# A change to a kernel

A Trainium2 kernel in raw Bass. Each change is traced through the code before it is run; then its result is given, and at the end why.

## The inputs

From the reference program:

~~~python
D_MODEL = 1024
BATCH = 1
SEQ = 256
DEPTH = 2
N_MIXERS = 2
N_CONV_LAYERS = (DEPTH + 1) // 2
N_MLA_LAYERS = DEPTH // 2
N_DENSE_LAYERS = (DEPTH + 1) // 2
N_MOE_LAYERS = DEPTH // 2
CONV_WIDTH = 3
N_HEADS = 8
QK_NOPE_DIM = 128
QK_ROPE_DIM = 64
QK_HEAD_DIM = QK_NOPE_DIM + QK_ROPE_DIM
V_HEAD_DIM = 128
Q_LORA_RANK = 384
KV_LORA_RANK = 256
ROPE_THETA = 10000.0
Q_BLOCK = 128
D_FF_DENSE = 2816
N_EXPERTS = 8
TOP_K = 2
D_FF_EXPERT = 2048
EPS = 1e-6
N_A_LAYERS = (DEPTH + N_MIXERS - 1) // N_MIXERS
N_B_LAYERS = DEPTH // N_MIXERS
ATTN_HEAD_DIM = 128
ATTN_HEADS = D_MODEL // ATTN_HEAD_DIM
MOBA_BLOCK = 256
MOBA_TOPK = 3
Q_CHUNK = 128
SSM_EXPAND = 2
SSM_D_INNER = SSM_EXPAND * D_MODEL
SSM_HEAD_DIM = 64
SSM_HEADS = SSM_D_INNER // SSM_HEAD_DIM
SSM_GROUPS = 8
SSM_HEADS_PER_GROUP = SSM_HEADS // SSM_GROUPS
SSM_STATE = 128
SSM_CONV = 4
SSM_CHUNK = 128
SSM_CONV_DIM = SSM_D_INNER + 2 * SSM_GROUPS * SSM_STATE
D_FF = 2816
_drawn_inputs = setup_inputs
def setup_inputs(seed=0):
    out = dict(first_inputs(seed))
    for name, value in second_inputs(seed + 1).items():
        if name != "x":
            out[name + "_2"] = value
    return out
def setup_inputs(seed=0):
    import zlib
    import numpy as np
    out = dict(_drawn_inputs(seed))
    spreads = {}
    factors = {'mla_q_a_norm': 8.0,
     'mla_kv_a_norm': 5.093,
     'mla_q_norm': 8.0,
     'mla_k_norm': 6.369,
     'attn_q_norm_2': 5.921,
     'attn_k_norm_2': 6.226,
     'ssm_conv_b_2': 3.164,
     'ffn2_norm_2': 5.463,
     'ssm_d_2': 2.784,
     'ssm_norm_2': 10.627}
    for name, (base, spread) in spreads.items():
        noise = np.random.default_rng([zlib.crc32(name.encode()), seed]).standard_normal(out[name].shape)
        drawn = base * np.exp(spread * noise) if base else spread * noise
        out[name] = __import__('jax').numpy.asarray(drawn.astype(out[name].dtype))
    for name, factor in factors.items():
        out[name] = (out[name] * factor).astype(out[name].dtype)
    return out
~~~

## The kernel

This version passes the check below. Parts that the changes do not touch are left out, as marked.

~~~python
import numpy as np
import concourse.bass as bass
from concourse import mybir
from concourse.alu_op_type import AluOpType as ALU
from contextlib import ExitStack
F32 = mybir.dt.float32
F32R = mybir.dt.float32r
I32 = mybir.dt.int32
ACT = mybir.ActivationFunctionType
AX = mybir.AxisListType
P = 128
SEQ = 256
NT = SEQ // P
D = 1024
KT = D // P
RAW = 6
SPLIT = 3
SLAB = 2048
EPS = 1e-6
# ... lines 20 to 22 left out
FC = 256
HEADS = 8
QK_NOPE, QK_ROPE = 128, 64
# ... lines 26 to 28 left out
HEAD = 128
THETA = 10000.0
D_INNER = 2048
SSM_HEADS = 32
SSM_HEAD = 64
GROUPS = 8
PER_GROUP = SSM_HEADS // GROUPS
# ... lines 36 to 42 stand in the diff
    with ctx:
        def sb(name, shape, dt=F32):
            return ctx.enter_context(nc.sbuf_tensor(name, shape, dt))
        def sem(name):
            return ctx.enter_context(nc.semaphore(name))
        raw = sb("raw", [P, RAW, SLAB])
        whi = sb("whi", [P, SPLIT, SLAB], F32R)
        wlo = sb("wlo", [P, SPLIT, SLAB], F32R)
# ... lines 51 to 53 left out
        slab_used = sem("slab_used")
        x = sb("x", [P, NT, D])
        actA_hi = sb("actA_hi", [P, KT, SEQ], F32R)
        actA_lo = sb("actA_lo", [P, KT, SEQ], F32R)
        actB_hi = sb("actB_hi", [P, KT, SEQ], F32R)
        actB_lo = sb("actB_lo", [P, KT, SEQ], F32R)
        hT_hi = sb("hT_hi", [P, 2 * SEQ], F32R)
        hT_lo = sb("hT_lo", [P, 2 * SEQ], F32R)
        h_tok = sb("h_tok", [P, NT, FC])
        silu_g = sb("silu_g", [P, NT, FC])
# ... lines 64 to 66 left out
        ident = sb("ident", [P, P])
# ... lines 68 to 71 left out
        n_rstd = sb("n_rstd", [P, 10, NT])
        n_half = sb("n_half", [P, 64])
        aux = sb("aux", [P, 1408])
        gains = aux[:, 0:640]
        rope_cos = aux[:, 640:832].rearrange("p (t n) -> p t n", t=NT)
        rope_sin = aux[:, 832:1024].rearrange("p (t n) -> p t n", t=NT)
        mask = aux[:, 1024:1408]
        aux2 = sb("aux2", [P, 512])
        ident_r = sb("ident_r", [P, P], F32R)
        later_r = sb("later_r", [P, P], F32R)
# ... lines 82 to 85 left out
        qk_ss = sb("qk_ss", [P, 2, 16])
        qk_rstd = sb("qk_rstd", [P, 2, 16])
        lat_ss = sb("lat_ss", [P, 2, NT])
        lat_rstd = sb("lat_rstd", [P, 2, NT])
        s_max = sb("s_max", [P, HEADS, NT])
        s_neg = sb("s_neg", [P, HEADS, NT])
        s_sum = sb("s_sum", [P, HEADS, NT])
        s_inv = sb("s_inv", [P, HEADS, NT])
        acc = ctx.enter_context(nc.psum_tensor("acc", [P, 4, 512], F32))
        gu = ctx.enter_context(nc.psum_tensor("gu", [P, 2, 512], F32))
        tp = ctx.enter_context(nc.psum_tensor("tp", [P, 2, 512], F32))
        banks6 = [acc[:, 0], acc[:, 1], acc[:, 2], acc[:, 3], gu[:, 0], gu[:, 1]]
        x_loaded = sem("x_loaded")
        gains_loaded = sem("gains_loaded")
# ... lines 100 to 102 left out
        tables_ready = sem("tables_ready")
# ... lines 104 to 111 left out
        x_ready = sem("x_ready")
        acc_half = sem("acc_half")
        norm_sum = sem("norm_sum")
        norm_rstd = sem("norm_rstd")
# ... lines 116 to 123 left out
        V_MIX, V_FFN, V_CONV, V_QA, V_KVA = (0, 0), (0, 16), (0, 32), (0, 56), (0, 59)
# ... lines 125 to 132 left out
        class Stage:
            def __init__(self, kind, kw):
# ... lines 135 to 140 left out
                self.n, self.sems, self.mem, self.parts = kw.get("n"), kw.get("sems"), kw.get("mem"), kw.get("parts")
                self.Dh, self.half, self.rope0 = kw.get("Dh"), kw.get("half"), kw.get("rope0")
                self.angle0, self.gain0 = kw.get("angle0"), kw.get("gain0")
# ... lines 144 to 150 stand in the diff
            f = Stage(kind, kw)
            for k, n in zip(("slab", "tp", "hi", "x", "chunk", "norm"), (slabs, tp, hi, x, chunk, norm)):
                count[k] += n
            stages.append(f)
        def ffn_stage(C, scale, experts=1, gates=None):
# ... lines 156 to 162 left out
        def out_stage(act, ready):
            stage("out", slabs=4, x=2, act=act, ready=ready)
        def attention_sems(n):
            return {k: sem(f"{k}{n}") for k in ("qk_square", "qk_sum", "qk_scaled", "qk_root", "qk_done", "head_T", "head_q",
                                                "head_k", "head_scores", "head_masked", "head_max", "head_exp", "head_p",
                                                "head_pT", "head_pcopy", "head_o", "head_ohi", "head_olo")}
        def attention_stage(n, **kw):
            f_sems = attention_sems(n)
            stage("attention", n=n, sems=f_sems, **kw)
            return f_sems
        conv_lo = sem("conv_lo")
        A, B = (actA_hi, actA_lo), (actB_hi, actB_lo)
# ... lines 175 to 178 left out
        def latent_mixer():
            norm_stage((V_MIX, 8))
            stage("mla_down", slabs=4, tp=3, hi=3)
            stage("mla_up", slabs=7)
            q = attention_stage(1, Dh=QK_NOPE + QK_ROPE, half=QK_ROPE // 2, rope0=QK_NOPE, angle0=0, gain0=0,
                                parts=[(0, QK_NOPE), (QK_NOPE, QK_ROPE)], mem=mla_mem)
# ... lines 185 to 194 stand in the diff
            ffn_stage(F_EXPERT // FC, None, EXPERTS, gates)
        def state_space_mixer():
# ... lines 197 to 203 left out
        def area(at, n):
            return big[:, at:at + n]
        mla_dn = area(0, NT * DOWN).rearrange("p (t n) -> p t n", t=NT)
        mla_qk = [area(1408 + 3072 * w, 3072).rearrange("p (t h n) -> p t h n", t=NT, h=HEADS) for w in range(2)]
        mla_v = area(7552, 2048).rearrange("p (t n) -> p t n", t=NT)
        mla_mem = dict(qk=mla_qk, v=mla_v, s=area(9600, 3072), pT=area(1408, 3072),
# ... lines 210 to 220 stand in the diff
                latent_mixer,
                experts_mixture,
# ... lines 223 to 231 left out
        for f, after in zip(stages, stages[1:]):
            if after.kind == "attention":
                f.attention = after
        for before, f, after in zip([None] + stages[:-1], stages, stages[1:] + [None]):
# ... lines 236 to 243 stand in the diff
        vT = big[:, 0:2 * (SEQ + 2)].rearrange("p (b n) -> p b n", b=2)
        cT = big[:, 600:600 + 512]
# ... lines 246 to 252 left out
        def small(n, at=0):
            return silu_g[:, :, :].rearrange("p t n -> p (t n)")[:, at:at + n]
        def small2(n, at=0):
# ... lines 256 to 302 left out
        sd_cb, sd_seg, sd_cbe, sd_exp, sd_x, sd_m, sd_y, sd_st, sd_read, sd_sq, sd_root, sd_tok = [sem(n) for n in (
            "sd_cb", "sd_seg", "sd_cbe", "sd_exp", "sd_x", "sd_m", "sd_y", "sd_st", "sd_read", "sd_sq", "sd_root", "sd_tok")]
# ... lines 305 to 315 stand in the diff
        block = ctx.enter_context(nc.Block())
        def used(e, base, k, i=0, per=0):
            e.wait_ge(slab_used, base + k + 1 + SPLIT + RAW * i + RAW * per)
# ... lines 319 to 387 left out
        def _(pool):
# ... lines 389 to 423 left out
            for f in stages_used:
# ... lines 425 to 435 left out
                if f.kind == "ssm_in":
# ... lines 437 to 441 left out
                    for v, name in ((skip_bc, "ssm_d_2"), (bias_bc, "ssm_dt_bias_2"), (alog_bc, "ssm_a_log_2")):
                        pool.dma_start(v, a[name].broadcast_to([P, SSM_HEADS])).then_inc(ssm_rows, 16)
                if f.kind == "ssd":
                    for half in range(2):
                        pool.wait_ge(sd_sq, 8 * (half + 1))
                        ss, rstd, power = [v.rearrange("p (t g) -> p t g", t=NT)[:, :, 4 * half:4 * half + 4]
                                           for v in (qk_ss[:, 0, :], qk_rstd[:, 0, :], n_half[:, 0:16])]
                        pool.tensor_scalar(ss, ss, 1.0 / (D_INNER // GROUPS), EPS, ALU.mult, ALU.add)
                        pool.drain()
                        pool.tensor_tensor(rstd, ss, power, ALU.pow).then_inc(sd_root, 1)
# ... lines 452 to 457 stand in the diff
                        pool.tensor_scalar(lat_ss[:, w, :], lat_ss[:, w, :], 1.0 / n, EPS, ALU.mult, ALU.add)
                        pool.drain()
                        pool.tensor_tensor(lat_rstd[:, w, :], lat_ss[:, w, :], n_half[:, 0:NT], ALU.pow).then_inc(lat_root, 1)
                elif f.kind == "attention":
                    for w in range(2):
                        pool.wait_ge(f.sems["qk_sum"], w + 1)
                        pool.tensor_scalar(qk_ss[:, w, :], qk_ss[:, w, :], 1.0 / f.Dh, EPS, ALU.mult, ALU.add)
                        pool.drain()
                        pool.tensor_tensor(qk_rstd[:, w, :], qk_ss[:, w, :], n_half[:, 0:16], ALU.pow).then_inc(f.sems["qk_root"], 1)
        @block.scalar
        def _(act):
            def split_hi(base, k, i, per):
                n0 = base + k
                act.wait_ge(raw_full[n0 % RAW], 16 * (n0 // RAW + 1) + 16 * i + 16 * per)
                act.wait_ge(slab_used, n0 + 1 + RAW * i + RAW * per)
                act.activation(whi[:, n0 % SPLIT], raw[:, n0 % RAW], ACT.Copy).then_inc(slab_hi, 1)
            def ahead(base, k, i=0, per=0):
                if base + k + 2 < total_slabs:
                    split_hi(base, k + 2, i, per)
# ... lines 477 to 491 left out
            def norm_early(f):
                if f is not None:
                    norm_hi(f, (0, 1))
            def norm_late(f):
                if f is not None:
                    norm_hi(f, (2, 3))
                    squares(f)
# ... lines 499 to 571 left out
            def head_squares(f, w, heads, junk):
                act.drain()
                n = QK_NOPE if f.n == 1 else f.Dh
                for t in range(NT):
                    for h in heads:
                        j = t * len(heads) + h - heads[0]
                        r = act.activation(junk[:, j * n:(j + 1) * n], f.mem["qk"][w][:, t, h, 0:n], ACT.Square,
                                           accum_out=qk_ss[:, w, t * HEADS + h:t * HEADS + h + 1])
                if heads[-1] == HEADS - 1:
                    r.then_inc(f.sems["qk_square" if f.n == 1 else "qk_sum"], 1)
            def heads_scaled(f, w, t):
                act.wait_ge(f.sems["qk_root"], w + 1)
                for h in range(HEADS):
                    v = f.mem["qk"][w][:, t, h, 0:QK_NOPE if f.n == 1 and w else f.Dh]
                    r = act.activation(v, v, ACT.Copy, scale=qk_rstd[:, w, t * HEADS + h:t * HEADS + h + 1])
                r.then_inc(f.sems["qk_scaled"], 1)
            def attention(f):
# ... lines 589 to 595 left out
                def softmax(h):
                    act.wait_ge(q["head_max"], h + 1)
                    for t in range(NT):
                        v = s[:, h * 384 + t * P:h * 384 + (t + 1) * P + t * P]
                        act.activation(v, v, ACT.Exp, bias=s_neg[:, h, t:t + 1],
                                       accum_out=s_sum[:, h, t:t + 1]).then_inc(q["head_exp"], 1)
# ... lines 602 to 612 left out
                for h in range(HEADS + 1):
                    if h < HEADS:
                        act.wait_ge(q["head_pT"], h + 1)
                        act.activation(mem["pT"][:, h * 384:(h + 1) * 384], gu[:, h % 2, 0:384],
                                       ACT.Copy).then_inc(q["head_pcopy"], 1)
# ... lines 618 to 623 stand in the diff
                    if 2 <= p < 8:
                        act.wait_ge(tp_full, f.u0 + p - 1)
# ... lines 626 to 629 left out
                for n in range(25):
                    ahead(f.s0, n)
                    if n == 0:
                        act.wait_ge(ssm_rows, 48)
                        act.activation(decay_rate, alog_bc, ACT.Exp).then_inc(a_rate, 1)
                        used(act, f.s0, 0)
                        act.activation(dt_heads, gu[0:SSM_HEADS, 0, 0:SEQ], ACT.Copy).then_inc(dt_copied, 1)
# ... lines 637 to 724 left out
            for f in stages_used[1:]:
# ... lines 726 to 771 left out
                elif f.kind == "mla_up":
                    for n in range(7):
# ... lines 774 to 782 left out
                        if n < 3:
                            for t in range(NT):
                                r = act.activation(area(1408 + 1536 * t + 512 * n, 512), bank[:, t], ACT.Copy,
                                                   scale=rms[:, t:t + 1])
                        else:
                            for t in range(NT):
                                kv = bank[:, t].rearrange("p (h n) -> p h n", h=2)
                                h0 = 2 * (n - 3)
                                act.activation(mla_qk[1][:, t, h0:h0 + 2, 0:QK_NOPE], kv[:, :, 0:HEAD], ACT.Copy,
                                               scale=rms[:, t:t + 1])
# ... lines 793 to 795 left out
                        if n >= 3:
                            if n == 3:
                                for t in range(NT):
                                    r = act.activation(rope_key_sq[:, t * QK_ROPE:(t + 1) * QK_ROPE], mla_dn[:, t, LATENT:],
# ... lines 800 to 823 stand in the diff
                        g = n // 3
                        if n % 3 == 0:
                            used(act, f.s0, n)
                            act.activation(cT, banks6[n % 3], ACT.Copy).then_inc(conv_c, 1)
                        if n % 3 == 2:
                            act.wait_ge(conv_g, g + 1)
                            act.activation(actB_hi[:, 2 * g:2 * g + 2, :].rearrange("p b n -> p (b n)"), gT,
                                           ACT.Copy).then_inc(conv_hi, 1)
# ... lines 832 to 840 left out
        def _(dve):
# ... lines 842 to 846 left out
            def ahead(base, k, i=0, per=0):
                if base + k + 2 < total_slabs:
                    split_lo(base, k + 2, i, per)
# ... lines 850 to 858 left out
            def norm_early(f):
                if f is not None:
                    norm_lo(f, (0, 1))
            def norm_late(f):
                if f is not None:
                    norm_lo(f, (2, 3))
# ... lines 865 to 875 left out
            def add_half(n, source, scale=1.0):
                for t in range(NT):
                    xs = x[:, t, n * 512:(n + 1) * 512]
                    r = dve.scalar_tensor_tensor(xs, source(t), scale if isinstance(scale, float) else scale(t), xs,
                                                 ALU.mult, ALU.add)
                r.then_inc(x_ready, 1)
# ... lines 882 to 927 left out
            def rotate_heads(f, w, t):
                half, r0 = f.half, f.rope0
                cos, sin = [z[:, t, f.angle0:f.angle0 + half].unsqueeze(1).broadcast_to([P, HEADS, half])
                            for z in (rope_cos, rope_sin)]
                v = f.mem["qk"][w][:, t]
                n = HEADS * half
                temp = [f.mem["s"][:, j * n:(j + 1) * n].rearrange("p (h n) -> p h n", h=HEADS) for j in range(4)]
# ... lines 935 to 945 stand in the diff
                    v = f.mem["qk"][w][:, t, h, 0:n]
                    dve.scalar_tensor_tensor(v, v, qk_rstd[:, w, t * HEADS + h:t * HEADS + h + 1], head_gains(f, w)[:, 0:n],
                                             ALU.mult, ALU.mult)
            def attention(f):
                q = f.sems
                mem = f.mem
                s = mem["s"]
                scale = float(f.Dh) ** -0.5
                if f.n == 1:
# ... lines 955 to 959 left out
                    for i, (w, t, n) in enumerate(((0, 1, f.Dh), (1, 0, QK_NOPE), (1, 1, QK_NOPE))):
                        dve.wait_ge(q["qk_scaled"], i + 1)
# ... lines 962 to 981 left out
                def normalised(h):
                    dve.wait_ge(q["head_exp"], 2 * (h + 1))
                    dve.reciprocal(s_inv[:, h, :], s_sum[:, h, :])
                    dve.drain()
                    for t in range(NT):
                        v = s[:, h * 384 + t * P:h * 384 + (2 * t + 1) * P]
                        r = dve.tensor_scalar(v, v, s_inv[:, h, t:t + 1], None, ALU.mult)
                    r.then_inc(q["head_p"], 1)
                for h in range(HEADS + 2):
# ... lines 991 to 995 left out
                            r = dve.tensor_copy(mem["stage"][h % 2][1][0:dn, n * SEQ:(n + 1) * SEQ],
                                                gu[0:dn, 1, n * SEQ:(n + 1) * SEQ])
# ... lines 998 to 1000 left out
                    if h >= 2:
                        normalised(h - 2)
                for h in range(HEADS):
# ... lines 1004 to 1009 stand in the diff
                def choose(e):
                    for t in range(NT):
# ... lines 1012 to 1310 left out
            for f in stages_used[1:]:
# ... lines 1312 to 1337 left out
                elif f.kind == "mla_up":
                    q = f.attention
                    for n in range(7):
                        ahead(f.s0, n)
                        if n == 4:
                            dve.wait_ge(q.sems["qk_square"], 1)
                            dve.tensor_reduce(qk_ss[:, 0, :], q.mem["s"].rearrange("p (g n) -> p g n", n=q.Dh), AX.X,
                                              ALU.add).then_inc(q.sems["qk_sum"], 1)
                            dve.wait_ge(gains_loaded, 64)
                            dve.wait_ge(tables_ready, 1)
                        if n == 5:
                            g = head_gains(q, 1)[:, QK_NOPE:]
                            v = mla_dn[:, :, LATENT:]
                            half = QK_ROPE // 2
                            dve.wait_ge(rope_key_done, 1)
                            dve.tensor_tensor(v, v, g.unsqueeze(1).broadcast_to([P, NT, QK_ROPE]), ALU.mult)
                            temp = [q.mem["s"][:, 64 * j:64 * (j + 1)].rearrange("p (t n) -> p t n", t=NT) for j in range(4)]
# ... lines 1355 to 1370 stand in the diff
                        g = n // 3
                        bank = banks6[n % 3].rearrange("p (b n) -> p b n", b=2)
# ... lines 1373 to 1409 left out
        def _(pe):
            def wait_slab(base, k, i=0, per=0):
                pe.wait_ge(slab_split, base + k + 1 + RAW + RAW * i + RAW * per)
            def three(o, xh, xl, wh, wl, start, stop):
                pe.matmul(o, xh, wh, start=start, stop=False)
                pe.matmul(o, xh, wl, start=False, stop=False)
                return pe.matmul(o, xl, wh, start=False, stop=stop)
# ... lines 1417 to 1433 left out
            def norm_early(f):
                if f is not None:
                    norm_T(f, (0, 1))
            def norm_late(f):
                if f is not None:
                    norm_T(f, (2, 3))
# ... lines 1440 to 1444 left out
            def operand_ready(f, kt):
                pe.wait_ge(tp_read, f.u0 - 3 + kt // 2)
# ... lines 1447 to 1545 left out
            def attention(f):
# ... lines 1547 to 1558 left out
                def scores(h):
                    pe.wait_ge(q["head_q"], h + 1)
                    pe.wait_ge(q["head_k"], h + 1)
                    if h >= 4:
                        pe.wait_ge(q["head_masked"], h - 3)
                    qT, kT = mem["stage"][h % 2]
                    for t in range(NT):
                        for n, (d0, dn) in enumerate(f.parts):
                            r = pe.matmul(acc[:, h % 4, t * P:(2 * t + 1) * P],
                                          qT[0:dn, n * SEQ + t * P:n * SEQ + (t + 1) * P], kT[0:dn, n * SEQ:n * SEQ + (t + 1) * P],
                                          start=n == 0, stop=n == len(f.parts) - 1)
                    r.then_inc(q["head_scores"], 1)
                def probs(h):
                    pe.wait_ge(q["head_p"], h + 1)
                    if h >= 2:
                        pe.wait_ge(q["head_pcopy"], h - 1)
                    for b in range(3):
                        r = pe.transpose(gu[:, h % 2, b * P:(b + 1) * P],
                                         mem["s"][:, h * 384 + b * P:h * 384 + (b + 1) * P], ident[:, :])
                    r.then_inc(q["head_pT"], 1)
                def values(h):
                    pe.wait_ge(q["head_pcopy"], h + 1)
                    if h >= 4:
                        pe.wait_ge(q["head_olo"], h - 3)
                    pT = mem["pT"][:, h * 384:(h + 1) * 384]
                    hs = slice(h * HEAD, (h + 1) * HEAD)
                    pe.matmul(acc[:, h % 4, 0:SEQ], mem["v"][:, 0, hs], pT[:, 0:SEQ], start=True, stop=False)
                    pe.matmul(acc[:, h % 4, P:SEQ], mem["v"][:, 1, hs], pT[:, SEQ:], start=False,
                              stop=True).then_inc(q["head_o"], 1)
# ... lines 1588 to 1592 left out
                probs(0)
                for h in range(HEADS):
# ... lines 1595 to 1600 stand in the diff
                for kt in range(KT):
                    es = slice(kt * EXPERTS, (kt + 1) * EXPERTS)
# ... lines 1603 to 1819 left out
            for f in stages_used:
# ... lines 1821 to 1868 left out
                elif f.kind == "mla_up":
                    pe.wait_ge(tp_read, f.u0 - 1)
                    for n in range(7):
                        wait_slab(f.s0, n)
                        if n == 3:
                            pe.wait_ge(tp_read, f.u0)
# ... lines 1875 to 1888 stand in the diff
                    ffn(f)
def constants():
# ... lines 1891 to 1893 left out
def slabs(v):
    out = []
    def rows(w, width, kts):
        for c in range(0, w.shape[1], width):
            for ks in kts:
                block = w[P * ks[0]:P * (ks[-1] + 1), c:c + width].reshape(len(ks), P, -1)
                out.append(block.transpose(1, 0, 2).reshape(P, -1))
    def swiglu(gate, up, down):
        chunks = gate.shape[1] // FC
        ups, downs = [], []
        for c in range(chunks):
            cs = slice(c * FC, (c + 1) * FC)
# ... lines 1906 to 1909 left out
    def ffn(*experts):
# ... lines 1911 to 1913 left out
        for n in range(1, len(ups)):
            out.extend(ups[n])
# ... lines 1916 to 1921 stand in the diff
    ffn((v["ffn_w_gate"][0], v["ffn_w_up"][0], v["ffn_w_down"][0]))
    rows(v["mla_w_down"][0], 352, halves)
    rows(v["mla_w_uq"][0], 512, [[0, 1, 2]])
    rows(v["mla_w_ukv"][0], 512, [[0, 1]])
# ... lines 1926 to 1933 stand in the diff
    rows(ssm[:, 3 * D_INNER:], SSM_HEADS, all_k)
    rows(ssm[:, D_INNER:3 * D_INNER], 256, all_k)
# ... lines 1936 to 1962 left out
~~~

## The check

Each version is built for the chip and then run in the instruction-level simulator with its race detector on. The run must end, and the outputs must be finite and agree with the reference within bounds. A version can fail by a data race, a semaphore race, a deadlock, NaN or inf, wrong values, a read of memory that it has not written, or a refusal by the build. The simulator fills memory that was never written with NaN and refuses most reads of bytes that still belong to an earlier tile. The race detector takes semaphore waits and drains, with what follows from them, as order. Queue order serves between TensorE's matmuls and transposes, except in the row-tile case below; on another engine it does not order a compute instruction's write after an earlier compute instruction's read, whatever the distance. It also counts as data races, when nothing orders them, two engines on one PSUM bank and 32-partition quadrant, reads included; two matmuls from different row tiles of one tiling mode into one bank and quadrant; and two Pool instructions in which different Q7 cores both read or both write the same 16 partitions, the cores being counted from each operand's start partition. A wait on an engine's compute instruction covers its earlier compute instructions. Most reads of SBUF or PSUM bytes last written under another tensor's name are refused, padding included.

## Change 1, to the kernel above

~~~diff
--- before.py
+++ after.py
@@ -36,7 +36,7 @@
 TAPS = 4
 OPERAND_AT = 15
 WIDTHS = {"conv_in": [2048] * 12, "out": [2048] * 4, "mla_down": [1408] * 4, "mla_up": [1536] * 3 + [1024] * 4,
-          "qkv": [2048] * 12, "ssm_in": [256] + [2048] * 24, "ssm_out": [2048] * 8}
+          "moba": [2048] * 16, "ssm_in": [256] + [2048] * 24, "ssm_out": [2048] * 8}
 START, STOP = 0, 99
 def program(nc, a, out):
     ctx = ExitStack()
@@ -144,7 +144,7 @@
                 self.deferred, self.fn, self.dm = kw.get("deferred"), kw.get("fn"), kw.get("dm")
                 self.early = self.late = False
                 self.attention = None
-                self.before = self.after = None
+                self.before = self.after = self.after_next = None
         stages = []
         count = dict(slab=0, tp=0, hi=0, x=0, chunk=0, norm=0)
         def stage(kind, slabs=0, tp=0, hi=0, x=0, chunk=0, norm=0, **kw):
@@ -185,10 +185,7 @@
             out_stage(B, (q["head_olo"], HEADS))
         def block_attention_mixer():
             norm_stage((V_MIX2, 0))
-            stage("qkv", slabs=12)
-            q = attention_stage(2, Dh=HEAD, half=HEAD // 2, rope0=0, angle0=QK_ROPE // 2, gain0=2 * (QK_NOPE + QK_ROPE),
-                                parts=[(0, HEAD)], mem=moba_mem)
-            out_stage(B, (q["head_olo"], HEADS))
+            stage("moba", slabs=16, x=2)
         def experts_mixture():
             norm_stage((V_FFN, 8))
             stage("router")
@@ -210,11 +207,23 @@
                        stage=[(h_tok[:, :, :].rearrange("p t n -> p (t n)"), silu_g[:, :, :].rearrange("p t n -> p (t n)")),
                               (area(0, 512), area(512, 512))])
         qkv = area(0, 6144).rearrange("p (t n) -> p t n", t=NT)
-        moba_mem = dict(qk=[qkv[:, :, 1024 * w:1024 * (w + 1)].rearrange("p t (h n) -> p t h n", h=HEADS) for w in range(2)],
-                        v=qkv[:, :, 2048:3072], s=area(6144, 3072), pT=area(9216, 3072),
-                        stage=[(h_tok[:, :, :].rearrange("p t n -> p (t n)"), silu_g[:, :, :].rearrange("p t n -> p (t n)")),
-                               (area(12288, 256), area(12544, 256))])
-        head_junk, rope_key_sq, moba_junk = tp[:, 0, :], tp[:, 1, 0:NT * QK_ROPE], area(9216, 1024)
+        mb_cos_term, mb_sin_term, mb_square = area(6144, 1024), area(7168, 1024), area(8192, 1024)
+        mb_p = [area(9216 + 384 * n, 384) for n in range(2)]
+        mb_pT = [area(9984 + 384 * n, 384) for n in range(2)]
+        mb_cos, mb_sin = [[area(10752 + 256 * (2 * w + n), 256).rearrange("p (t n) -> p t n", t=NT) for w in range(2)]
+                          for n in range(2)]
+        mb_qkT = [v[:, :, :].rearrange("p t n -> p (t n)") for v in (h_tok, silu_g)]
+        mb_S, mb_T, mb_P = [gu[:, 1], tp[:, 0]], gu[:, 0], tp[:, 1]
+        (mb_tables, mb_evac, mb_squared, mb_summed, mb_rstd, mb_ready, mb_transposed, mb_staged, mb_scores, mb_bias, mb_exp,
+         mb_prob, mb_probT, mb_probcopy, mb_values, mb_ohi, mb_olo, mb_half) = [sem("mb_" + n) for n in (
+             "tables", "evac", "squared", "summed", "rstd", "ready", "transposed", "staged", "scores", "bias", "exp",
+             "prob", "probT", "probcopy", "values", "ohi", "olo", "half")]
+        def mb_heads(w, quad):
+            return qkv[:, :, 1024 * w + 512 * quad:1024 * w + 512 * quad + 512].rearrange("p t (h n) -> p t h n", h=4)
+        def mb_stat(v, w, h, t):
+            at = 8 * (h // 4) + 4 * t + h % 4
+            return v[:, w, at:at + 1]
+        head_junk, rope_key_sq = tp[:, 0, :], tp[:, 1, 0:NT * QK_ROPE]
         rope_key_ss = sb("rope_key_ss", [P, NT])
         plan = [conv_mixer,
                 lambda: swiglu((V_FFN, 0), 1.0),
@@ -236,8 +245,10 @@
             if f.kind == "norm" and f.deferred:
                 if before is not None and before.gates is None:
                     before.after, f.early = f, True
-                if after.kind in ("ffn", "mla_down", "qkv"):
+                if after.kind in ("ffn", "mla_down", "moba"):
                     after.before, f.late = f, True
+        for f, after in zip(stages, stages[3:]):
+            f.after_next = after.kind
         total_slabs = count["slab"]
         tables_at = [f for f in stages if f.kind not in ("norm", "conv_in")][0]
         x_total = count["x"]
@@ -305,11 +316,11 @@
         sq_junk, y_off = small(256, 0), sb("y_off", [P, 256])[:, :]
         mla_evac = sem("mla_evac")
         rope_key_done = sem("rope_key_done")
-        qkv_evac = sem("qkv_evac")
         inv_freq = area(7168, 96)
         pos_int = area(7296, 4).bitcast(I32).rearrange("p (w t) -> p w t", w=2)
         pos_f = area(7312, 4).rearrange("p (w t) -> p w t", w=2)
         ang = area(7328, 3 * 192).rearrange("p (a n) -> p a n", a=3)
+        MB_ORDER = [(w, quad) for quad in range(2) for w in range(3)]
         banks_pair = [acc[:, 0:2, :], acc[:, 2:4, :], gu[:, :, :]]
         def banks_pair_of(n):
             return [banks_pair[n][:, 0], banks_pair[n][:, 1]]
@@ -452,6 +463,28 @@
                 if f.kind == "norm":
                     if f.m or f.deferred:
                         root(f)
+                if f.kind == "norm" and f.after_next == "moba":
+                    pool.wait_ge(tables_ready, 1)
+                    pool.wait_ge(gains_loaded, 64)
+                    angle, half = slice(QK_ROPE // 2, QK_ROPE // 2 + HEAD // 2), HEAD // 2
+                    for w in range(2):
+                        g0 = 2 * (QK_NOPE + QK_ROPE) + HEAD * w
+                        g1, g2 = [gains[:, g0 + half * n:g0 + half * (n + 1)].unsqueeze(1).broadcast_to([P, NT, half])
+                                  for n in range(2)]
+                        pool.tensor_tensor(mb_cos[w][:, :, 0:half], rope_cos[:, :, angle], g1, ALU.mult)
+                        pool.tensor_tensor(mb_cos[w][:, :, half:], rope_cos[:, :, angle], g2, ALU.mult)
+                        pool.tensor_tensor(mb_sin[w][:, :, 0:half], rope_sin[:, :, angle], g2, ALU.mult)
+                        pool.tensor_tensor(mb_sin[w][:, :, half:], rope_sin[:, :, angle], g1, ALU.mult).then_inc(mb_tables, 1)
+                if f.kind == "moba":
+                    for n in range(4):
+                        w, at = n % 2, slice(8 * (n // 2), 8 * (n // 2) + 8)
+                        pool.wait_ge(mb_summed, n + 1)
+                        if w == 0:
+                            pool.tensor_scalar(qk_ss[:, 0, at], qk_ss[:, 0, at], HEAD * EPS, None, ALU.add)
+                        else:
+                            pool.tensor_scalar(qk_ss[:, 1, at], qk_ss[:, 1, at], 1.0 / HEAD, EPS, ALU.mult, ALU.add)
+                        pool.drain()
+                        pool.tensor_tensor(qk_rstd[:, w, at], qk_ss[:, w, at], n_half[:, 0:8], ALU.pow).then_inc(mb_rstd, 1)
                 elif f.kind == "mla_down":
                     pool.wait_ge(lat_sum, 4)
                     for w, n in enumerate((Q_RANK, KV_RANK)):
@@ -618,6 +651,63 @@
                     if h:
                         act.wait_ge(q["head_o"], h)
                         act.activation(actB_hi[:, h - 1, :], acc[:, (h - 1) % 4, 0:SEQ], ACT.Copy).then_inc(q["head_ohi"], 1)
+            def moba(f):
+                def evacuated(c):
+                    w, quad = MB_ORDER[c]
+                    used(act, f.s0, 2 * c + 1)
+                    cs = slice(1024 * w + 512 * quad, 1024 * w + 512 * quad + 512)
+                    for t in range(NT):
+                        r = act.activation(qkv[:, t, cs], acc[:, 2 * (c % 2) + t], ACT.Copy, scale=n_rstd[:, f.m - 1, t:t + 1])
+                    r.then_inc(mb_evac, 1)
+                    if w < 2:
+                        if quad or w:
+                            act.wait_ge(mb_summed, 2 * quad + w)
+                        act.drain()
+                        act.activation(mb_square.rearrange("p (t n) -> p t n", t=NT), qkv[:, :, cs], ACT.Square
+                                       ).then_inc(mb_squared, 1)
+                def staged(h):
+                    act.wait_ge(mb_transposed, h + 1)
+                    if h >= 2:
+                        act.wait_ge(mb_scores, h - 1)
+                    act.activation(mb_qkT[h % 2], mb_T, ACT.Copy).then_inc(mb_staged, 1)
+                def exponents(h):
+                    act.wait_ge(mb_bias, h + 1)
+                    if h >= 2:
+                        act.wait_ge(mb_probT, h - 1)
+                    for t in range(NT):
+                        cs = slice(t * P, (2 * t + 1) * P)
+                        r = act.activation(mb_p[h % 2][:, cs], mb_S[h % 2][:, cs], ACT.Exp, bias=s_neg[:, h, t:t + 1],
+                                           scale=mb_stat(qk_rstd, 0, h, t), accum_out=s_sum[:, h, t:t + 1])
+                    r.then_inc(mb_exp, 1)
+                def values_hi(h):
+                    act.wait_ge(mb_values, h + 1)
+                    act.activation(actB_hi[:, h, :], mb_T[:, 0:SEQ], ACT.Copy).then_inc(mb_ohi, 1)
+                def beat(b, quad):
+                    if b % 2 == 0 and b < 8:
+                        staged(4 * quad + b // 2)
+                    if b % 2 == 1 and 5 <= b < 13:
+                        exponents(4 * quad + (b - 5) // 2)
+                    if b % 2 == 0 and 12 <= b < 20:
+                        values_hi(4 * quad + (b - 12) // 2)
+                norm_late(f.before)
+                for n in range(16):
+                    if n < 14:
+                        ahead(f.s0, n)
+                    if n == 0:
+                        act.wait_ge(norm_rstd, f.m)
+                    if 6 <= n < 11:
+                        for b in range(4 * (n - 6), 4 * (n - 6) + 4):
+                            beat(b, 0)
+                    if n % 2 and n < 12:
+                        evacuated(n // 2)
+                    if n in (12, 13):
+                        for b in range(8 * (n - 12), 8 * (n - 12) + 8):
+                            beat(b, 1)
+                ahead(f.s0, 14)
+                for b in range(16, 20):
+                    beat(b, 1)
+                norm_early(f.after)
+                ahead(f.s0, 15)
             def ssm_in(f):
                 def silu_conv(p):
                     act.wait_ge(sx_conv, p + 1)
@@ -800,24 +890,8 @@
                                                        ACT.Square, accum_out=rope_key_ss[:, t:t + 1])
                                 r.then_inc(rope_key_done, 1)
                             head_squares(f.attention, 1, [2 * (n - 3), 2 * (n - 3) + 1], head_junk)
-                elif f.kind == "qkv":
-                    for n in range(12):
-                        ahead(f.s0, n)
-                        if n == 0:
-                            norm_late(f.before)
-                            act.wait_ge(norm_rstd, f.m)
-                        if n % 2:
-                            c = n // 2
-                            used(act, f.s0, n)
-                            for t in range(NT):
-                                r = act.activation(qkv[:, t, 512 * c:512 * (c + 1)], banks_pair[(c + 2) % 3][:, t], ACT.Copy,
-                                                   scale=n_rstd[:, f.m - 1, t:t + 1])
-                            r.then_inc(qkv_evac, 1)
-                        if n in (2, 4, 6, 8):
-                            half = (n // 2 - 1) % 2
-                            head_squares(f.attention, n // 6, list(range(4 * half, 4 * half + 4)), moba_junk)
-                        if n in (5, 7, 9, 10):
-                            heads_scaled(f.attention, n // 9, (5, 7, 9, 10).index(n) % 2)
+                elif f.kind == "moba":
+                    moba(f)
                 elif f.kind == "conv_in":
                     for n in range(12):
                         ahead(f.s0, n)
@@ -935,11 +1009,6 @@
                 rotate(v[:, :, r0:r0 + half], v[:, :, r0 + half:r0 + 2 * half], cos, sin, temp).then_inc(f.sems["qk_done"], 1)
             def head_gains(f, w):
                 return gains[:, f.gain0 + w * f.Dh:f.gain0 + (w + 1) * f.Dh]
-            def block_heads(f, w, t):
-                v = f.mem["qk"][w][:, t]
-                dve.wait_ge(f.sems["qk_scaled"], 2 * w + t + 1)
-                dve.tensor_tensor(v, v, head_gains(f, w).unsqueeze(1).broadcast_to([P, HEADS, f.Dh]), ALU.mult)
-                rotate_heads(f, w, t)
             def latent_scaled(f, w, t, n):
                 dve.wait_ge(f.sems["qk_root"], w + 1)
                 for h in range(HEADS):
@@ -1004,6 +1073,92 @@
                     dve.wait_ge(q["head_ohi"], h + 1)
                     dve.tensor_tensor(actB_lo[:, h, :], acc[:, h % 4, 0:SEQ], actB_hi[:, h, :].bitcast(F32),
                                       ALU.subtract).then_inc(q["head_olo"], 1)
+            def moba(f):
+                half = HEAD // 2
+                def heads_ready(w, quad):
+                    n = 2 * quad + w
+                    v = mb_heads(w, quad)
+                    cos, sin = [z[w].unsqueeze(2).broadcast_to([P, NT, 4, HEAD]) for z in (mb_cos, mb_sin)]
+                    by_cos, by_sin = [z.rearrange("p (t h n) -> p t h n", t=NT, h=4) for z in (mb_cos_term, mb_sin_term)]
+                    dve.wait_ge(mb_squared, n + 1)
+                    dve.tensor_reduce(qk_ss[:, w, 8 * quad:8 * quad + 8], mb_square.rearrange("p (g n) -> p g n", n=HEAD), AX.X,
+                                      ALU.add).then_inc(mb_summed, 1)
+                    dve.tensor_tensor(by_cos, v, cos, ALU.mult)
+                    dve.tensor_tensor(by_sin[:, :, :, 0:half], v[:, :, :, half:], sin[:, :, :, 0:half], ALU.mult)
+                    dve.tensor_tensor(by_sin[:, :, :, half:], v[:, :, :, 0:half], sin[:, :, :, half:], ALU.mult)
+                    dve.drain()
+                    dve.tensor_tensor(v[:, :, :, 0:half], by_cos[:, :, :, 0:half], by_sin[:, :, :, 0:half], ALU.subtract)
+                    r = dve.tensor_tensor(v[:, :, :, half:], by_cos[:, :, :, half:], by_sin[:, :, :, half:], ALU.add)
+                    if w:
+                        dve.drain()
+                        dve.wait_ge(mb_rstd, n + 1)
+                        r = dve.tensor_tensor(v, v, qk_rstd[:, 1, 8 * quad:8 * quad + 8].rearrange(
+                            "p (t h) -> p t h", t=NT).unsqueeze(3).broadcast_to([P, NT, 4, HEAD]), ALU.mult)
+                    r.then_inc(mb_ready, 1)
+                def maxima(h):
+                    dve.wait_ge(mb_scores, h + 1)
+                    for t in range(NT):
+                        dve.tensor_reduce(s_max[:, h, t:t + 1], mb_S[h % 2][:, t * P:(2 * t + 1) * P], AX.X, ALU.max)
+                    dve.drain()
+                    if h % 4 == 0:
+                        dve.wait_ge(mb_rstd, 2 * (h // 4) + 1)
+                    for t in range(NT):
+                        r = dve.scalar_tensor_tensor(s_neg[:, h, t:t + 1], s_max[:, h, t:t + 1], -1.0,
+                                                     mb_stat(qk_rstd, 0, h, t), ALU.mult, ALU.mult)
+                    r.then_inc(mb_bias, 1)
+                def normalised(h):
+                    dve.wait_ge(mb_exp, h + 1)
+                    dve.reciprocal(s_inv[:, h, :], s_sum[:, h, :])
+                    dve.drain()
+                    for t in range(NT):
+                        v = mb_p[h % 2][:, t * P:(2 * t + 1) * P]
+                        r = dve.tensor_scalar(v, v, s_inv[:, h, t:t + 1], None, ALU.mult)
+                    r.then_inc(mb_prob, 1)
+                def probs_copied(h):
+                    dve.wait_ge(mb_probT, h + 1)
+                    if h >= 2:
+                        dve.wait_ge(mb_values, h - 1)
+                    dve.tensor_copy(mb_pT[h % 2], mb_P[:, 0:384]).then_inc(mb_probcopy, 1)
+                def values_lo(h):
+                    dve.wait_ge(mb_ohi, h + 1)
+                    dve.tensor_tensor(actB_lo[:, h, :], mb_T[:, 0:SEQ], actB_hi[:, h, :].bitcast(F32),
+                                      ALU.subtract).then_inc(mb_olo, 1)
+                def beat(b, quad):
+                    if b % 2 == 0 and 4 <= b < 12:
+                        maxima(4 * quad + (b - 4) // 2)
+                    if b % 2 == 1 and 7 <= b < 15:
+                        normalised(4 * quad + (b - 7) // 2)
+                    if b % 2 == 1 and 9 <= b < 17:
+                        probs_copied(4 * quad + (b - 9) // 2)
+                    if b % 2 == 1 and 13 <= b < 21:
+                        values_lo(4 * quad + (b - 13) // 2)
+                norm_late(f.before)
+                for n in range(16):
+                    if n < 14:
+                        ahead(f.s0, n)
+                    if n == 2:
+                        dve.wait_ge(mb_tables, 2)
+                    if n in (2, 4):
+                        heads_ready(n // 2 - 1, 0)
+                    if 6 <= n < 11:
+                        for b in range(4 * (n - 6), 4 * (n - 6) + 4):
+                            beat(b, 0)
+                    if n == 11:
+                        beat(20, 0)
+                    if n in (8, 10):
+                        heads_ready(n // 2 - 4, 1)
+                    if n in (12, 13):
+                        for b in range(8 * (n - 12), 8 * (n - 12) + 8):
+                            beat(b, 1)
+                ahead(f.s0, 14)
+                for b in range(16, 20):
+                    beat(b, 1)
+                dve.wait_ge(mb_half, 1)
+                add_half(0, lambda t: acc[:, t])
+                norm_early(f.after)
+                used(dve, f.s0, 15)
+                add_half(1, lambda t: acc[:, 2 + t])
+                ahead(f.s0, 15)
             def routed(f):
                 C = f.C
                 v, g0 = V_FFN, KT
@@ -1355,16 +1510,8 @@
                             rotate(v[:, :, 0:half], v[:, :, half:], rope_cos[:, :, 0:half], rope_sin[:, :, 0:half], temp)
                         if n == 6:
                             latent_scaled(q, 0, 0, q.Dh)
-                elif f.kind == "qkv":
-                    for n in range(12):
-                        ahead(f.s0, n)
-                        if n == 0:
-                            norm_late(f.before)
-                        if n == 6:
-                            dve.wait_ge(gains_loaded, 64)
-                            dve.wait_ge(tables_ready, 1)
-                        if n in (6, 8, 10, 11):
-                            block_heads(f.attention, n // 10, (6, 8, 10, 11).index(n) % 2)
+                elif f.kind == "moba":
+                    moba(f)
                 elif f.kind == "conv_in":
                     for n in range(12):
                         ahead(f.s0, n)
@@ -1595,6 +1742,114 @@
                     if h + 1 < HEADS:
                         probs(h + 1)
                     values(h)
+            def moba(f):
+                def transposed(h):
+                    if h % 4 == 0:
+                        pe.wait_ge(mb_ready, 2 * (h // 4) + 2)
+                    if h % 4:
+                        pe.wait_ge(mb_staged, h)
+                    elif h:
+                        pe.wait_ge(mb_olo, h)
+                    for w in range(2):
+                        for t in range(NT):
+                            r = pe.transpose(mb_T[:, w * SEQ + t * P:w * SEQ + (t + 1) * P], mb_heads(w, h // 4)[:, t, h % 4],
+                                             ident[:, :])
+                    r.then_inc(mb_transposed, 1)
+                def scores(h):
+                    pe.wait_ge(mb_staged, h + 1)
+                    if h >= 2:
+                        pe.wait_ge(mb_exp, h - 1)
+                    qkT = mb_qkT[h % 2]
+                    for t in range(NT):
+                        pe.matmul(mb_S[h % 2][:, t * P:(2 * t + 1) * P], qkT[:, t * P:(t + 1) * P], qkT[:, SEQ:SEQ + (t + 1) * P],
+                                  start=True, stop=False)
+                        r = pe.matmul(mb_S[h % 2][:, 2 * t * P:(2 * t + 1) * P], later_r[:, :], ident_r[:, :], start=False, stop=True)
+                    r.then_inc(mb_scores, 1)
+                def probs(h):
+                    pe.wait_ge(mb_prob, h + 1)
+                    if h:
+                        pe.wait_ge(mb_probcopy, h)
+                    for b in range(3):
+                        r = pe.transpose(mb_P[:, b * P:(b + 1) * P], mb_p[h % 2][:, b * P:(b + 1) * P], ident[:, :])
+                    r.then_inc(mb_probT, 1)
+                def values(h):
+                    pe.wait_ge(mb_probcopy, h + 1)
+                    if h % 4:
+                        pe.wait_ge(mb_olo, h)
+                    else:
+                        pe.wait_ge(mb_staged, h + 4)
+                    pT = mb_pT[h % 2]
+                    v = [qkv[:, t, 2048 + h * HEAD:2048 + (h + 1) * HEAD] for t in range(NT)]
+                    if h % 4 == 0:
+                        pe.wait_ge(mb_evac, 3 * (h // 4) + 3)
+                    pe.matmul(mb_T[:, 0:SEQ], v[0], pT[:, 0:SEQ], start=True, stop=False)
+                    pe.matmul(mb_T[:, P:SEQ], v[1], pT[:, SEQ:], start=False, stop=True).then_inc(mb_values, 1)
+                def beat(b, quad):
+                    if b % 2 == 0 and b < 8:
+                        transposed(4 * quad + b // 2)
+                    if b % 2 == 1 and 3 <= b < 11:
+                        scores(4 * quad + (b - 3) // 2)
+                    if b % 2 == 0 and 8 <= b < 16:
+                        probs(4 * quad + (b - 8) // 2)
+                    if b % 2 == 1 and 11 <= b < 19:
+                        values(4 * quad + (b - 11) // 2)
+                def projected(n):
+                    c, sl = n // 2, (f.s0 + n) % SPLIT
+                    w = [z[:, sl].rearrange("p (k n) -> p k n", n=512) for z in (whi, wlo)]
+                    if n % 2 == 0 and c >= 2:
+                        pe.wait_ge(mb_evac, c - 1)
+                    for j in range(4):
+                        kt = 4 * (n % 2) + j
+                        if n < 2:
+                            operand_ready(f, kt)
+                        if n == 0 and j == 2:
+                            norm_late(f.before)
+                        for t in range(NT):
+                            ts = slice(t * P, (t + 1) * P)
+                            r = three(acc[:, 2 * (c % 2) + t], actA_hi[:, kt, ts], actA_lo[:, kt, ts], w[0][:, j], w[1][:, j],
+                                      kt == 0, kt == 7)
+                            if j == 3 and t == 1:
+                                r.then_inc(slab_used, 1)
+                        if n >= 6:
+                            beat(4 * (n - 6) + j, 0)
+                def out_part(n, half, beats=False):
+                    sl = (f.s0 + n) % SPLIT
+                    w = [z[:, sl].rearrange("p (k n) -> p k n", k=2) for z in (whi, wlo)]
+                    ns = slice(512 * half, 512 * half + 512)
+                    for j in range(2):
+                        kt = 2 * (n - 12) + j
+                        for t in range(NT):
+                            ts = slice(t * P, (t + 1) * P)
+                            r = three(acc[:, 2 * half + t], actB_hi[:, kt, ts], actB_lo[:, kt, ts], w[0][:, j, ns], w[1][:, j, ns],
+                                      kt == 0, kt == 7)
+                            if beats:
+                                if half and j and t:
+                                    r.then_inc(slab_used, 1)
+                                beat(8 * (n - 12) + 4 * half + 2 * j + t, 1)
+                    return r
+                for n in range(12):
+                    wait_slab(f.s0, n)
+                    projected(n)
+                for n in (12, 13):
+                    wait_slab(f.s0, n)
+                    if n == 12:
+                        pe.wait_ge(mb_olo, 4)
+                        pe.wait_ge(mb_evac, 5)
+                    out_part(n, 0, True)
+                    if n == 12:
+                        pe.wait_ge(mb_evac, 6)
+                    out_part(n, 1, True)
+                for b in range(16, 19):
+                    beat(b, 1)
+                wait_slab(f.s0, 14)
+                pe.wait_ge(mb_olo, 6)
+                out_part(14, 0)
+                wait_slab(f.s0, 15)
+                pe.wait_ge(mb_olo, 8)
+                out_part(15, 0).then_inc(mb_half, 1)
+                out_part(14, 1).then_inc(slab_used, 1)
+                norm_early(f.after)
+                out_part(15, 1).then_inc(slab_used, 1)
             def router(f):
                 pe.wait_ge(router_done, 1)
                 pe.wait_ge(tp_read, f.u0)
@@ -1875,14 +2130,8 @@
                         if n >= 2:
                             pe.wait_ge(mla_evac, n - 1)
                         rows_slab(f, n, *B, [0, 1, 2] if n < 3 else [3, 4], 512, banks_pair_of(n % 2), True, True)
-                elif f.kind == "qkv":
-                    for n in range(12):
-                        wait_slab(f.s0, n)
-                        c = n // 2
-                        if n >= 6:
-                            pe.wait_ge(qkv_evac, c - 2)
-                        rows_slab(f, n, *A, list(range(4 * (n % 2), 4 * (n % 2) + 4)), 512, banks_pair_of((c + 2) % 3),
-                                  n % 2 == 0, n % 2 == 1, n < 2, (lambda: norm_late(f.before)) if n == 0 else None)
+                elif f.kind == "moba":
+                    moba(f)
                 elif f.kind == "ffn" and f.gates is not None:
                     one_tile_or_all(pe, lambda: routed(f), lambda: ffn(f))
                 elif f.kind == "ffn":
@@ -1916,6 +2165,7 @@
             out.append(downs[n - 1])
         out.append(downs[-1])
     halves, all_k = [[0, 1, 2, 3], [4, 5, 6, 7]], [list(range(KT))]
+    pairs_k = [[0, 1], [2, 3], [4, 5], [6, 7]]
     conv = v["conv_w_in"][0].reshape(D, 3, 4, 256)
     rows(np.ascontiguousarray(conv[:, [1, 2, 0]].transpose(0, 2, 1, 3)).reshape(D, 3 * D), 256, all_k)
     rows(v["conv_w_out"][0], 512, halves)
@@ -1926,8 +2176,9 @@
     rows(v["mla_w_o"][0], 512, halves)
     ffn(*[(v["moe_w_gate"][0, e], v["moe_w_up"][0, e], v["moe_w_down"][0, e]) for e in range(EXPERTS)])
     ffn((v["ffn1_w_gate_2"][0], v["ffn1_w_up_2"][0], v["ffn1_w_down_2"][0]))
-    rows(v["attn_w_qkv_2"][0], 512, halves)
-    rows(v["attn_w_o_2"][0], 512, halves)
+    qkv = v["attn_w_qkv_2"][0].reshape(D, 3, 2, 512)
+    rows(np.ascontiguousarray(qkv.transpose(0, 2, 1, 3)).reshape(D, 3 * D), 512, halves)
+    rows(v["attn_w_o_2"][0], 1024, pairs_k)
     ffn((v["ffn2_w_gate_2"][0], v["ffn2_w_up_2"][0], v["ffn2_w_down_2"][0]))
     ffn((v["ffn1_w_gate_2"][1], v["ffn1_w_up_2"][1], v["ffn1_w_down_2"][1]))
     ssm = v["ssm_w_in_2"][0]
~~~

### Trace

1. Hunks in order.
- WIDTHS: "qkv" becomes "moba", 16 slabs of 2048.
- Stage gains `after_next`. `block_attention_mixer` becomes norm plus `stage("moba", slabs=16, x=2)`.
- New views of `big`, beside the unchanged qkv 0-6144: cos/sin terms 6144-8192, square 8192-9216, p 9216, pT 9984, tables 10752-11776. `mb_T`=gu0, `mb_S`=gu1/tp0, `mb_P`=tp1. Eighteen new semaphores.
- `after.kind` test, `after_next` loop, `MB_ORDER`; `qkv_evac` removed.
- Pool: gain-folded tables and rstd. ACT, DVE and PE: a `moba(f)` each; the old qkv branches and `block_heads` removed.
- Host slabs: qkv columns regrouped by quad, output weights in `pairs_k`.

2. Does the Pool branch still route correctly? `if f.kind == "moba": ... elif f.kind == "mla_down"` keeps the later arms for other kinds, and a norm enters only the two earlier ifs. `zip(stages, stages[3:])` marks the norm of norm, ffn, norm, moba; the printed slab order (`ffn1_w_*_2[0]`, then qkv) fits that, although the body of `ffn_stage` is left out. `mb_tables` reaches 2, matching `dve.wait_ge(mb_tables, 2)`.

3. Table area 10752-11776 overlaps the latent mixer's `s` (9600-12672). Pool writes it after `root(f)` of a norm whose sums follow the expert stage, and so follow the attention. What else uses `big` in the expert stage is left out.

4. Arithmetic. First half: v1·cos·g1 − v2·sin·g2; second: v2·cos·g2 + v1·sin·g1. That is the rotation with gains. For q, (sum + 128·EPS)^-0.5 equals rstd/sqrt(128), so the score scale is folded in and applied by Exp's `scale`. Statistic index 8·quad + 4t + h%4 matches the reduce over groups (t, h). Right.

5. Host slabs. Columns become (quad, w, 512), so chunk c is w=c%3, quad=c//3, which is MB_ORDER. Output slab n-12 holds rows kt=2(n-12) and the next by 1024 columns, in agreement with `k=2` in `out_part`. Widths are 4·512 and 2·1024, both 2048.

6. PSUM. acc pairs alternate by c%2; PE waits `mb_evac` c-1 before reuse, then 5 and 6 before output. `values` at h%4==0 waits `mb_staged` h+4, so all four transposes have left gu0; `transposed(4)` waits `mb_olo` 4. `scores(h)` waits `mb_exp` h-1 for its bank; `probs(h)` waits `mb_probcopy` h. DVE's max and ACT's Exp share a bank in turn through `mb_bias`. `norm_early` on PE comes after `mb_olo` 8, which covers the tp readers. In `scores`, the second t's start clears bits in a bank whose first group is already closed: harmless.

7. Deadlock. PE n=6 waits `mb_ready` 2, made by DVE at n=4 from ACT's n=3 square, which needs slab 3 used: earlier. Middle: `mb_olo` 4 comes from DVE b=19 at n=10, fed by PE b=17 at n=10. At n=12, slab 12's `slab_used` precedes PE beat 7, and ahead(13) on ACT/DVE follows beats 0-7 that need at most PE beat 7, which needs exp of head 4 at ACT b=5. Last: ahead(14) needs slab 13, released before PE beat 15; ahead(15) needs slab 14, released before the last part. No cycle shows.

8. Mask: `later_r` through `ident_r` accumulates later_r.T on diagonal blocks at columns 0-128 and 256-384, the right blocks. Its fill and the wait for it are left out, so its value stays unconfirmed.

9. Same-engine reuse on ACT. `mb_square` is rewritten after `act.wait_ge(mb_summed, 2 * quad + w)`: values 1, 2, 3 for the second to fourth writes, each from DVE's reduce of the preceding square. `act.drain()` stands between evacuation and Square. `mb_p` and `mb_qkT` wait on PE's reads. Ordered.

10. Same-engine reuse on DVE. `heads_ready` has one pair of scratch views, `mb_cos_term` and `mb_sin_term`, for all four calls. Each call writes them, drains, then reads them in
`dve.tensor_tensor(v[:, :, :, 0:half], by_cos[...], by_sin[...], ALU.subtract)` and the add. For w=0 no drain follows; only `r.then_inc(mb_ready, 1)`. What separates the reads of call (0,0) at n=2 from the writes of call (1,0) at n=4? Between them lie ahead(3), ahead(4), the wait `mb_squared` 2 and a reduce into qk_ss; the reduce orders nothing.

11. Can any wait bring those reads back as finished? `mb_ready` 1 is waited on by nobody: PE waits 2 and 4. `mb_squared` 2 follows ACT's `mb_summed` 1, which sits on the reduce of call (0,0), before the reads, and slab 3 used; slab 3's split was queued by DVE's ahead(1), also before them. The first split after the reads is slab 5's (ahead(3)). ahead(4) concerns slab 6, whose slot was freed by slab 3. PE's use of slab 5 is not waited for by then. `mb_rstd` 2 is waited for only after the new writes. So no semaphore chain covers the reads. A drain within split_lo would; its body is left out, and it shows in the printed lines only as a split with slab waits.

12. The other pairs. (1,0)→(0,1): w=1 has `dve.drain()` after the reads: closed. (0,1)→(1,1): n=9's beats call `normalised`, which drains: closed. Only (0,0)→(1,0) stays open. On VectorE the Trainium skill says the per-op pipeline flush is a start-to-start gap, not a visibility fence, and the check does not accept queue order for a write after an earlier read. The removed `block_heads` used other scratch, so it lends no wait here.

13. Remaining DVE places. `maxima` and `reciprocal` drain before their dependents; `mb_pT` waits `mb_values` h-1; `add_half(0)` reads acc 0-1 while PE writes acc 2-3, and half 1 waits slab 15. Closed.

14. Weighing. The unordered rewrite of `mb_cos_term`/`mb_sin_term` lies on every schedule of the printed lines, and comes before any score. The mask value and the hidden body of split_lo are the uncertainties. The forecast is a data race on VectorE's scratch between the first quad's q and k rotations.

Verdict before the run: it fails with a data race (chance of passing: 27 in 100).

### Result

The version failed with a data race.

~~~text
PsumBankConflict: PSUM bank conflict (core 0): PE WRITE(acc) and the earlier DVE READ(acc) both use PSUM bank 1, partitions 0-31, and nothing orders them: the earlier instruction is DVE instruction #856 and engine PE is only synchronized with DVE instructions through #853.
Prior Instruction I-5379 : DVE TensorScalarPtr wait:S[slab_used]>=292 out=[dt.float32@x_set+512:[[2048, 128], [1, 512]]] in=[dt.float32@acc_set+512:[[2048, 128], [1, 512]], 0.5, dt.float32@x_set+512:[[2048, 128], [1, 512]]] op0=AluOpType.mult reverse0=False op1=AluOpType.add reverse1=False apply_transpose=False is_tensor_scalar_addr=False is_scalar_tensor_tensor=True is_tensor_tensor_scan=False negate_second_output=False 
Current Instruction I-12223 :  PE Matmult out=[dt.float32@acc_set+512:[[2048, 128], [1, 512]]] in=[dt.float32r@whi_set+2048:[[6144, 128], [1, 512]], dt.float32r@actA_hi_set+128:[[2048, 128], [1, 128]]] start_tensor_calc=True stop_tensor_calc=False tile_size=(128, 128) tile_position=(0, 0) 
~~~

## Trying a fix

The PE matmul writes acc bank 1 from `actA_hi` offset 128: `projected(0)`, kt 0, t=1. DVE #856, waiting `slab_used` 292, reads that bank with factor 0.5 to update x columns 512-1023, the preceding FFN's second half. PE is synchronized only through DVE #853, since its first pairs precede `norm_late` at `j == 2`. The deleted `banks_pair_of((c + 2) % 3)` started in gu; the new `2 * (c % 2) + t` starts in acc. Chunk 0 must avoid acc until `norm_late`, whose transposes likely need the whole second half of x. Gu is again the place: it keeps the early matmuls and is free until the beats. Steps 10-12 also found unordered rewriting of `mb_cos_term` and `mb_sin_term`; a drain has to close that separate fault.

~~~diff
--- before.py
+++ after.py
@@ -658,5 +658,6 @@
                     cs = slice(1024 * w + 512 * quad, 1024 * w + 512 * quad + 512)
                     for t in range(NT):
-                        r = act.activation(qkv[:, t, cs], acc[:, 2 * (c % 2) + t], ACT.Copy, scale=n_rstd[:, f.m - 1, t:t + 1])
+                        r = act.activation(qkv[:, t, cs], banks_pair_of(c % 2 if c else 2)[t], ACT.Copy,
+                                           scale=n_rstd[:, f.m - 1, t:t + 1])
                     r.then_inc(mb_evac, 1)
                     if w < 2:
@@ -1096,4 +1097,5 @@
                             "p (t h) -> p t h", t=NT).unsqueeze(3).broadcast_to([P, NT, 4, HEAD]), ALU.mult)
                     r.then_inc(mb_ready, 1)
+                    dve.drain()
                 def maxima(h):
                     dve.wait_ge(mb_scores, h + 1)
@@ -1807,5 +1809,5 @@
                         for t in range(NT):
                             ts = slice(t * P, (t + 1) * P)
-                            r = three(acc[:, 2 * (c % 2) + t], actA_hi[:, kt, ts], actA_lo[:, kt, ts], w[0][:, j], w[1][:, j],
+                            r = three(banks_pair_of(c % 2 if c else 2)[t], actA_hi[:, kt, ts], actA_lo[:, kt, ts], w[0][:, j], w[1][:, j],
                                       kt == 0, kt == 7)
                             if j == 3 and t == 1:
~~~

Chunk 0 now uses gu, as before the change, and acc is first written at n=2, after `norm_late`. PE waits `mb_evac` 1 at n=4, before any beat reuses gu, so ACT's evacuation is covered. The drain after every `heads_ready` also closes the scratch reuse, and no semaphore count changes. The order from `norm_late` rests on left-out lines, though the old qkv stage also wrote acc at n=2. Further faults later in the new stage, hidden until now, are the main risk. Chance of passing: 77 in 100.

The patched version passed the check.

The run confirms the bank change and the drain together for the simulator; the patched version was not run on a chip. The gu choice cures the bank fault and keeps the early matmuls. That `norm_late` covers the residual reads is a guess at left-out lines; an explicit `x_ready` wait before n=2 would state it. The drain was never tested alone, and is more than needed for w=1, which already drains between its scratch reads and the next call's writes.

## Why change 1 failed

The rule stands in the message and in the Trainium skill's PSUM page: a TensorE write overlapping a VectorE read of one bank and quadrant raises `PSUM_COLLISION`. So a chip could be harmed too, and the early overwrite could also spoil the residual (not run). Before the change, these lines were protected by starting chunk 0 in gu. The waits in `wait_slab` and `operand_ready` are meant for the operands and had reached DVE only through #853 at this matmul, short of #856, and `if n % 2 == 0 and c >= 2` adds none for chunk 0.

The trace in hindsight. The forecast of a data race was right, its place was not: the trace blamed the `mb_cos_term`/`mb_sin_term` scratch. Step 6 followed acc only within the new stage and never asked who still read it at entry.

Step 12 is false in "used other scratch": `rotate_heads` took four 512-column temps from `f.mem["s"]`, there `area(6144, 3072)`, so 6144-8192, exactly the two new views. Step 14 ranked that rewrite first; the acc pair, at slab 0, was the one reported.

On the printed lines the scratch rewrite likely also fails the check, but no run reported it, and nothing here shows that a chip would meet it. Steps 2, 3, 8 and 11 rested partly on left-out lines. The passing run, which keeps the mask matmul, settles step 8's doubt for the simulator.

To carry over. When a new stage changes which PSUM banks its first chunk writes, find which other engine in the preceding stage still reads or writes those banks and check that PE's waits before that first write cover the last of those accesses, not only the operand it needs.
